# A change to a kernel

A Trainium2 kernel in raw Bass. Each change is traced through the code before it is run; then its result is given, and at the end why.

## The inputs

From the reference program:

~~~python
D_MODEL = 1024
BATCH = 1
SEQ = 256
DEPTH = 2
MLA_HEADS = 16
MLA_Q_RANK = 384
MLA_KV_RANK = 256
MLA_NOPE = 64
MLA_ROPE = 32
MLA_QK = MLA_NOPE + MLA_ROPE
MLA_V = 64
ROPE_THETA = 10000.0
Q_BLOCK = 128
GLA_HEADS = 4
GLA_DK = D_MODEL // 2 // GLA_HEADS
GLA_DV = D_MODEL // GLA_HEADS
GLA_GATE_RANK = 16
GLA_TAU = 16.0
GLA_CHUNK = 64
PEER_HEADS = 8
PEER_NKEYS = 128
PEER_EXPERTS = PEER_NKEYS * PEER_NKEYS
PEER_QDIM = 128
PEER_HALF = PEER_QDIM // 2
PEER_TOPK = 16
PEER_BLOCK = 128
NORM_EPS = 1e-6
N_MLA = (DEPTH + 1) // 2
N_GLA = DEPTH // 2
DEPTH_2 = 1
CHUNK = 64
D_CONV = 1024
CONV_WIDTH = 3
HEAD_DIM = 64
N_HEADS = 16
D_ATT = N_HEADS * HEAD_DIM
N_GROUPS = 4
EXPERTS_PER_GROUP = 8
N_EXPERTS = N_GROUPS * EXPERTS_PER_GROUP
TOP_K = 2
D_EXPERT = 512
MOE_BLOCK = 256
EPS = 1e-6
SPLITS = (D_CONV, D_CONV, D_CONV, D_ATT, D_ATT, D_ATT, N_HEADS, D_MODEL, D_MODEL)
D_IN_PROJ = sum(SPLITS)
_drawn_inputs = setup_inputs
def setup_inputs(seed=0):
    out = dict(first_inputs(seed))
    for name, value in second_inputs(seed + 1).items():
        if name != "x":
            out[name + "_2"] = value
    return out
def setup_inputs(seed=0):
    import zlib
    import numpy as np
    out = dict(_drawn_inputs(seed))
    spreads = {}
    factors = {'gla_b_g': 3.02, 'conv_b_2': 4.092, 'norm_final_g_2': 2.881}
    for name, (base, spread) in spreads.items():
        noise = np.random.default_rng([zlib.crc32(name.encode()), seed]).standard_normal(out[name].shape)
        drawn = base * np.exp(spread * noise) if base else spread * noise
        out[name] = __import__('jax').numpy.asarray(drawn.astype(out[name].dtype))
    for name, factor in factors.items():
        out[name] = (out[name] * factor).astype(out[name].dtype)
    return out
~~~

## The kernel

This version passes the check below. Parts that the changes do not touch are left out, as marked.

~~~python
import itertools
import numpy as np
import concourse.bass as bass
from concourse import mybir
from contextlib import ExitStack
P = 128
S, D = 256, 1024
NT = S // P
KD = D // P
BANK = 512
EPS = 1e-6
NEG = -1e30
QR, KVR, ROPE, NOPE, DV = 384, 256, 32, 64, 64
H, QK = 16, NOPE + ROPE
HALF = ROPE // 2
# ... lines 16 to 21 left out
FH, FD = 16, 64
# ... lines 23 to 35 left out
XB = 4
BEFORE = [("mla", 0), ("route", 0)]
BESIDE = [[("mla", 1), ("route", 1)], [("gla", 0), ("route", 2)], [("gla", 1), ("route", 3)], [("mix", 0)]]
AFTER = [("mix", 1), ("moe", 0)]
STAGES = BEFORE + [key for beside in BESIDE for key in beside] + AFTER
BETWEEN = {-1: ["gc0", "gc1"], 2: ["ga0", "ga1"], 5: ["yc0", "yc1"]}
LATER = {-1: ["later_cq", "later_ckv"], 1: ["later_q0"], 2: ["later_q1"], 3: ["later_q2"], 4: ["later_kv0"],
         5: ["later_kv1"], 6: ["later_kv2"]}
def attention_jobs(t, between={}):
    def other(g):
        jobs = between.get(g, [])
        return jobs if isinstance(jobs, list) else [jobs]
    jobs = [f"S{t}_0", f"S{t}_1"] + other(-1)
    for g in range(H // 2):
        jobs.append(f"T{t}_{g}")
        if g + 2 < H // 2:
            jobs.append(f"S{t}_{g + 2}")
        jobs += other(g) + [f"O{t}_{g}"]
    return jobs
def turned_jobs(t):
    return [f"oT{t}_0", f"oT{t}_1"]
def stage_jobs(stage, v):
    if stage == "mla":
        if v:
            return attention_jobs(1) + turned_jobs(1) + ["out0", "out1"]
        return (["x0", "x1", "down0", "down1", "later_x0", "later_x1", "later_down1", "cq", "ckv", "q0", "q1", "q2",
                 "kv0", "kv1", "kv2", "kv3", "later_down0"]
                + [f"qT{i}" for i in range(4)] + [f"kT{i}" for i in range(4)] + attention_jobs(0, LATER) + ["later_kv3"]
                + turned_jobs(0) + ["out0", "out1"] + [f"later_qT{i}" for i in range(4)])
    if stage == "route":
        if v == 0:
            return ["x0", "x1", "q0", "s0", "s1", "q1", "s2", "s3"] + [f"later_kT{i}" for i in range(4)]
        return ["x0", "x1", "q0", "q1"] + [f"s{i}" for i in range(4)]
    if stage == "gla":
        return ["x0", "x1", "q", "k", "v0", "v1", "r0", "r1", "low", "gate", "kd", "at", "kv00", "kv01", "kv10",
                "kv11", "o0", "o1", "oT0", "oT1", "out0", "out1"]
# ... lines 72 to 78 stand in the diff
def stage_steps(kind, stage, v):
    if kind == "dve":
        if stage == "mla":
            if v:
                return attention_order(1) + ["n1", "resid"]
            return (["xn", "cos_arg", "later_xn", "later_cos_arg", "lat", "qn", "kn", "later_lat"] + attention_order(0)
                    + ["n0", "later_qn", "resid"])
        if stage == "route":
            return (["xn", "later_kn", "shift0", "ready0"] if v == 0 else ["xn"]) + ["shift", "ready"]
        if stage == "gla":
            return ["xn", "abs", "b", "qd", "kd", "at", "state1", "on", "state2", "resid"]
        if stage == "mix":
            head = ["xn", "resid0"] if v else ["xn"]
            tail = ["rstd0", "m0", "m1", "xn0"] if v else ["m0", "m1"]
            return head + ["abs", "cum", "z", "convy"] + attention_order(v) + [f"n{v}"] + tail
        return ["resid1", "rstd1", "picked", "shift", "xn1", "keys", "sum0"]
    if stage == "mla":
        return ([] if v else ["trig", "later_trig"]) + [f"e{v}_{g}" for g in range(H // 2)]
    if stage == "route":
        return ["exp0", "exp"] if v == 0 else ["exp"]
    if stage == "gla":
        return ["exp", "ln", "eb", "ekd"]
    if stage == "mix":
        return ["exp", "ln"] + [f"e{v}_{g}" for g in range(H // 2)] + ["sig"]
    return ["exps", "square0"]
def number(lists):
    out, n = {}, 0
    for key in STAGES:
        for name in lists(*key):
            n += 1
            out[key + (name,)] = n
    return out
JOB = number(stage_jobs)
TWO_BANKS = {"mla": ["out"], "route": ["q"], "gla": ["v", "r", "out"],
         "mix": ["p", "cc", "cu", "cb", "q", "k", "v", "gc", "ga", "yc", "ya", "o"]}
PAIR_FIRST = ({key + (f"{m}0",) for key in STAGES if key not in (("mla", 0), ("route", 0)) for m in TWO_BANKS.get(key[0], [])}
              | {("gla", t, "q") for t in range(NT)})
def stage_banks(stage, v):
    alone = (stage, v) in (("mla", 0), ("mix", 1), ("moe", 0))
    return NB if alone else NB_ROWS
def banks():
    bank_of, before, used = {}, {}, [0] * NB
    for job, n in JOB.items():
        bank = min(range(stage_banks(*job[:2])), key=lambda b: used[b])
        bank_of[n], before[n] = bank, used[bank]
        used[bank] = n
    return bank_of, before
BANK_OF, BANK_BEFORE = banks()
STEP = {kind: number(lambda s, v, kind=kind: stage_steps(kind, s, v)) for kind in ("dve", "act")}
def stage_rows(stage, v):
    if stage == "mla":
        return {"S1_0": 2, "S1_1": 2, **{f"T1_{g}": 2 for g in range(H // 2)}, **{f"O1_{g}": 1 for g in range(H // 2)},
                "out0": 4, "out1": 4}
    if stage == "route":
        if v == 0:
            return {"later_kT3": FIRST_ROWS}
        done = FIRST_ROWS if v == 1 else 0
# ... lines 136 to 142 stand in the diff
    return {"x1": 2, "q": 3, "k": 3, "v0": 3, "v1": 3, "r0": 3, "r1": 3, "low": 1, "gate": 8, "kd": 1, "at": 1,
            "kv01": 1, "kv11": 3, "o1": 5, "oT1": 1, "out0": 3, "out1": 4}
PARTNER = {1: ("mla", 1), 2: ("gla", 0), 3: ("gla", 1)}
READY = 12
END = {1: P - READY, 2: P - READY - LAG - 1, 3: P - READY - LAG - 1}
FIRST_HEADS = 2
FIRST_STEPS, FIRST_PACE, FIRST_FAST = 3 * (PH - FIRST_HEADS), 2, 6
FIRST_BEFORE_SHIFT = FIRST_STEPS + FIRST_FAST * (FIRST_PACE - 1)
FIRST_ROWS = FIRST_BEFORE_SHIFT + 6
def v_ahead(n):
    return max(5, min(AHEAD, 5 + (n - FIRST_ROWS) // 2))
def gather_order():
    order, n = [("u", n) for n in range(RU)] + [("v", n) for n in range(RV)], RV
    for m in range(RU, NU):
        order.append(("u", m))
        while n < NU and n + v_ahead(n) <= m:
            order.append(("v", n))
            n += 1
    return order + [("v", m) for m in range(n, NU)]
def row_targets():
    out, n = [0] * len(JOB), 0
    for g, beside in enumerate(BESIDE):
        n = g * P + LAG + 1 if g else 0
        for key in ([("route", 0)] if g == 0 else []) + beside:
            more = stage_rows(*key)
            for name in stage_jobs(*key):
                n += more.get(name, 0)
                out[JOB[key + (name,)] - 1] = n
    return out
ROW_TARGET = row_targets()
SHARED = [NU - 1 - 2 * i for i in reversed(range(6))]
def summed(n):
    return n - sum(m < n for m in SHARED)
class Rows:
    def __init__(self, take):
        self.take, self.n = take, 0
    def one(self):
        self.take(self.n)
        self.n += 1
    def until(self, n):
        while self.n < n:
            self.one()
    def upto(self, job):
        self.until(ROW_TARGET[job - 1])
    def part(self, job, i, n):
        at = ROW_TARGET[job - 2]
        self.until(at + (ROW_TARGET[job - 1] - at) * i // n)
    def close(self, g):
        self.until((g + 1) * P + LAG + (1 if g < 3 else 0))
def stage_pieces(stage, v):
    def two(w, names, c0=0):
        return [(w, c0, BANK, names[0]), (w, c0 + BANK, BANK, names[1])]
    def pair(w, last, c0=0):
        return [(w, c0, 2 * BANK, last)]
    if stage == "mla":
        if v:
            return pair("mla_w_o", "out1")
        return ([("w_uq", i * BANK, BANK, f"later_q{i}") for i in range(3)]
                + [("w_ukv", 2 * i * BANK, 2 * BANK, f"later_kv{2 * i + 1}") for i in range(2)])
    if stage == "route":
        query = f"w_query{v // 2}"
        return [(f"ffn_gain{v // 2}", 0, D, "x1")] + (pair(query, "q1") if v else two(query, ["q0", "q1"]))
    if stage == "gla":
# ... lines 206 to 218 stand in the diff
def halves(what, c0, cols, last):
    if "gain" in what:
        return [(what, c0, cols, last, 0, 0)]
    k = depth(what)
    parts = -(-k * cols // PIECE)
    return [(what, c0, cols, last, i * k // parts, k // parts) for i in range(parts)]
PIECES = [(key, half) for key in STAGES for piece in stage_pieces(*key) for half in halves(*piece)]
def is_inner(n):
    what, _, _, _, k0, kn = PIECES[n][1]
    return "gain" not in what and k0 + kn < depth(what)
INNER = list(itertools.accumulate(int(is_inner(n)) for n in range(len(PIECES))))
def build(nc, a, out):
    f32, i32, u32 = mybir.dt.float32, mybir.dt.int32, mybir.dt.uint32
    ALU, ACT, AX = mybir.AluOpType, mybir.ActivationFunctionType, mybir.AxisListType
    X = AX.X
    ctx = ExitStack()
    with ctx:
        def sb(name, shape, dt=f32):
            return ctx.enter_context(nc.sbuf_tensor(name, shape, dt))
        def sem(name):
            return ctx.enter_context(nc.semaphore(name))
        h = sb("h", [P, NT, D])
        ident = sb("ident", [P, P])
        mask = sb("mask", [P, 2 * P])
        zeros, causal = mask[:, 0:P], mask[:, P:2 * P]
        ones = sb("ones", [P, P])
        before = sb("before", [P, P])
        chunk_causal = sb("chunk_causal", [P, CH])
        iota16 = sb("iota16", [P, PK])
        inv_freq = sb("inv_freq", [P, HALF])
        pos_i = sb("pos_i", [P, NT], i32)
        lat_gain = sb("lat_gain", [P, QR + KVR])
        qn_gain = sb("qn_gain", [P, QK])
# ... lines 252 to 258 left out
        b_forget = sb("b_forget", [FH, 1])
# ... lines 260 to 273 left out
        psum = ctx.enter_context(nc.psum_tensor("psum", [P, 8, BANK], f32))
# ... lines 275 to 333 left out
        x_qT, x_mT = carve(work, 6160, KD, P), carve(work, 6160, KD, P)
# ... lines 335 to 339 left out
        x_yc, x_out = carve(kept, 5120, D), carve(kept, 5120, D)
# ... lines 341 to 389 left out
        v_used = sem("v_used")
# ... lines 391 to 394 left out
        experts_added = sem("experts_added")
# ... lines 396 to 419 left out
        def job_bank(key, name):
            return psum[:, BANK_OF[JOB[key + (name,)]], :]
        def piece_source(what, c0, n, k0, kn):
            if what[:-1].endswith("_gain"):
                return a[what.split("_")[0] + "_norm_g"][int(what[-1]):int(what[-1]) + 1, :].to_broadcast([P, D])
            if what == "mix_gain":
                return a["norm_mix_g_2"].to_broadcast([P, D])
            w = {"w_down": a["mla_w_down"], "w_uq": a["mla_w_uq"], "w_ukv": a["mla_w_ukv"], "mla_w_o": a["mla_w_o"],
                 "gla_w_in": a["gla_w_in"], "gla_w_o": a["gla_w_o"], "w_in_2": a["w_in_2"],
                 "w_conv_out": a["w_conv_out_2"], "w_att_out": a["w_att_out_2"], "w_out": a["w_out_2"]}.get(what)
# ... lines 430 to 456 left out
        def _(sp):
# ... lines 458 to 479 left out
            def first_free(at):
                if at == 4:
                    sp.wait_ge(emptied, JOB[("mix", 1, "O1_7")])
                else:
                    turns = {5: (0,), 6: (1, 2), 7: (3, 4)}[at]
                    ends = [max(n for n in range(len(PIECES)) if slot_of(n) == s) for s in turns]
                    sp.wait_ge(emptied, max(JOB[("mix", 1, PIECES[n][1][3])] for n in ends))
# ... lines 487 to 528 left out
        def _(pool):
            pool.memset(ident[:], 0.0)
            pool.memset(causal, 0.0)
            pool.memset(ones[:], 1.0)
# ... lines 533 to 548 left out
            pool.affine_select(out=second, in_=ones[:, 0:CH], compare_op=ALU.is_ge, fill=0.0, base=CH,
# ... lines 550 to 581 left out
            pool.wait_ge(emptied, JOB[("mix", 1, "mT1")])
            pool.iota(e_iota, [[1, S]], base=0, channel_multiplier=0, allow_small_or_imprecise_dtypes=True).then_inc(e_iota_ready, 1)
        @block.vector
        def _(dve):
# ... lines 586 to 596 left out
            def got(key, name):
                last_got[0] = JOB[key + (name,)]
                rows_done.upto(last_got[0] - (0 if key + (name,) in PAIR_FIRST else 1))
                dve.wait_ge(emptied, last_got[0])
# ... lines 601 to 628 left out
            def attend(key, t, Sb, scale):
                w = (t + 1) * P
                for g in range(H // 2):
# ... lines 632 to 638 left out
                    more = mask[:, 2 * P - w:].unsqueeze(1).to_broadcast([P, 2, w])
# ... lines 640 to 679 left out
            def key_rope(t, lat):
# ... lines 681 to 686 left out
                x1, x2 = rope[:, 0:HALF], rope[:, HALF:]
                for j, (x, y) in enumerate(((x1, cos), (x2, sin), (x2, cos), (x1, sin))):
# ... lines 689 to 692 left out
            def query_norm(t, q):
# ... lines 694 to 699 left out
                x1, x2 = q[:, :, NOPE:NOPE + HALF], q[:, :, NOPE + HALF:QK]
                sin, cos = (m_trig[t][:, j, :].unsqueeze(1).to_broadcast([P, H, HALF]) for j in (2, 3))
                rope = m_rope if t == 0 else carve(work, 2048, 4, H, HALF)
                for j, (x, y) in enumerate(((x1, cos), (x2, sin), (x2, cos), (x1, sin))):
                    last = V_.tensor_tensor(rope[:, j], x, y, ALU.mult)
                link(last)
                V_.tensor_tensor(x1, rope[:, 0], rope[:, 1], ALU.subtract)
# ... lines 707 to 852 left out
            def row(n):
                if n >= P + LAG and (n - LAG) % P == 0:
                    add_experts((n - LAG) // P - 1)
                if n < NU:
                    g, r = n // P, n % P
                    tokens = psum[:, XB:XB + 2, :].rearrange("p a b -> p (a b)")
# ... lines 859 to 882 left out
            def add_experts(g):
                t = g % 2
                dve.wait_ge(v_used, summed((g + 1) * P))
                V_.tensor_tensor(h[:, t, :], h[:, t, :], psum[:, 6:8, :].rearrange("p a b -> p (a b)"),
# ... lines 887 to 890 left out
            def gla(t):
# ... lines 892 to 903 left out
                for hh in range(GH):
                    for c in range(2):
                        cs = slice(c * CH, (c + 1) * CH)
                        last = V_.tensor_tensor_scan(g_b[:, hh, cs], ones[:, 0:CH], g_z[:, hh, cs], 0.0, ALU.mult, ALU.add)
# ... lines 908 to 921 left out
                V("at", key)
                got(key, "kv01")
                kv = [x.rearrange("p (h v) -> p h v", h=GH) for x in g_kv]
                for hh in range(GH):
                    last = V_.scalar_tensor_tensor(g_mid[:, hh, :], g_state[:, hh, :], g_eb[:, hh, CH - 1:CH], kv[0][:, hh, :],
                                                   ALU.mult, ALU.add)
                link(last)
                V("state1", key)
                got(key, "o1")
                o3 = g_o.rearrange("p (h v) -> p h v", h=GH)
                sq = xn.rearrange("p (h v) -> p h v", h=GH)
                ss = small[:, 50:50 + GH]
                link(V_.tensor_tensor(sq, o3, o3, ALU.mult))
                part(1, 5)
                link(V_.tensor_reduce(ss, sq, X, ALU.add))
                part(2, 5)
                rstd(50, GH, GDV)
                part(3, 5)
                link(V_.tensor_tensor(o3, o3, ss.unsqueeze(2).to_broadcast([P, GH, GDV]), ALU.mult))
                link(V_.tensor_tensor(o3, o3, on_gain[:].unsqueeze(1).to_broadcast([P, GH, GDV]), ALU.mult))
                part(4, 5)
                link(V_.tensor_tensor(g_o, g_o, g_r, ALU.mult))
                V("on", key)
                for hh in range(GH):
                    last = V_.scalar_tensor_tensor(g_state[:, hh, :], g_mid[:, hh, :], g_eb[:, hh, P - 1:P], kv[1][:, hh, :],
                                                   ALU.mult, ALU.add)
                link(last)
                V("state2", key)
                got(key, "out1")
                link(V_.tensor_tensor(h[:, t, :], h[:, t, :], xn, ALU.add))
                V("resid", key)
            def mix(t):
                key = ("mix", t)
# ... lines 955 to 961 stand in the diff
                link(V_.scalar_tensor_tensor(x_nf[0:FH], x_f[0:FH], -1.0, x_f[0:FH], ALU.mult, ALU.max))
                V("abs", key)
                act_got(key, "ln", "f")
                if t == 0:
                    link(V_.memset(x_cum, 0.0))
                link(V_.scalar_tensor_tensor(x_f[0:FH], x_f[0:FH], 0.0, x_nf[0:FH], ALU.min, ALU.subtract))
                link(V_.tensor_tensor_scan(x_cum[0:FH, t * P:(t + 1) * P], ones[0:FH, :], x_f[0:FH],
                                           x_cum[0:FH, P - 1:P] if t else 0.0, ALU.mult, ALU.subtract))
                V("cum", key)
                if t == 0:
                    link(V_.memset(x_z[:, :, 0:2], 0.0))
                got(key, "cu1")
                link(V_.tensor_tensor(x_z[:, :, 2:], x_cc, x_cu, ALU.mult))
                V("z", key)
                got(key, "cb1")
                for i in range(3):
                    for c in range(KD):
                        if i == 0:
                            last = V_.tensor_scalar(x_acc[:, c, :], x_z[:, c, 0:P], conv_w[:, 0, c:c + 1], conv_b[:, c:c + 1],
                                                    ALU.mult, ALU.add)
                        else:
                            last = V_.scalar_tensor_tensor(x_acc[:, c, :], x_z[:, c, i:i + P], conv_w[:, i, c:c + 1],
                                                           x_acc[:, c, :], ALU.mult, ALU.add)
                    link(last)
                if t == 0:
                    V_.tensor_copy(x_z[:, :, 0:2], x_z[:, :, P:P + 2])
                link(V_.tensor_tensor(x_cb, x_cb, x_acc, ALU.mult))
                V("convy", key)
                attend(key, t, x_S, 1.0)
                divide(key, t, x_o)
                got(key, "yc1")
                dve.wait_ge(act_step, STEP["act"][key + ("sig",)])
                link(V_.tensor_tensor(x_yc, x_yc, x_gc, ALU.mult))
# ... lines 995 to 1018 left out
            def moe(v):
                key = ("moe", 0)
                for i in range(2):
                    cs = slice(i * BANK, (i + 1) * BANK)
                    got(("mix", 1), f"o{i}")
                    link(V_.tensor_tensor(h[:, 1, cs], h[:, 1, cs], x_out[:, cs], ALU.add))
# ... lines 1025 to 1083 left out
                def four(r, i, odd):
# ... lines 1085 to 1102 left out
                    V_.tensor_tensor(e_act.rearrange("q (j p) -> q p j", p=P), e_silu.rearrange("q (p j) -> q p j", p=P),
                                     psum[:, 7, :].rearrange("q (p j) -> q p j", p=P), ALU.mult).then_inc(e_act_ready, 1)
# ... lines 1105 to 1120 left out
                link(V_.tensor_tensor(h[:, 0, :], h[:, 0, :], psum[:, 0:2, :].rearrange("p a b -> p (a b)"), ALU.add))
                V("sum0", key)
                link(V_.tensor_tensor(h[:, 1, :], h[:, 1, :], psum[:, 2:4, :].rearrange("p a b -> p (a b)"), ALU.add))
# ... lines 1124 to 1132 left out
            run = {"mla": mla, "route": route, "gla": gla, "mix": mix, "moe": moe}
# ... lines 1134 to 1144 left out
        def _(act):
# ... lines 1146 to 1158 left out
            def table_for(func):
                A_.activation(small[:, 200:201], ones[:, 0:1], func)
# ... lines 1161 to 1338 left out
                        cs = slice(c * CH, (c + 1) * CH)
                        last = A_.activation(g_kd[:, hh, cs], g_b[:, hh, cs], ACT.Exp, scale=-1.0,
                                             bias=g_b[:, hh, (c + 1) * CH - 1:(c + 1) * CH])
                A("ekd", key, last)
                rows_done.upto(JOB[key + ("gate",)])
                copy(key, "kd", g_kdn)
                copy(key, "at", g_at, GH * CH)
                for c in range(2):
                    for i in range(2):
                        copy(key, f"kv{c}{i}", g_kv[c][:, i * BANK:(i + 1) * BANK])
                for i in range(2):
                    copy(key, f"o{i}", g_o[:, i * BANK:(i + 1) * BANK])
                for i in range(2):
                    copy(key, f"oT{i}", xT[:, 4 * i:4 * i + 4, :])
                for i in range(2):
                    copy(key, f"out{i}", xn[:, i * BANK:(i + 1) * BANK])
            def mix(t):
                key = ("mix", t)
                gates = iter(range(GANG))
                def row_major(name, dst, **how):
                    for i in range(2):
                        copy(key, f"{name}{i}", dst[:, i * BANK:(i + 1) * BANK], **how)
                def by_feature(name, dst, **how):
                    for i in range(2):
                        copy(key, f"{name}{i}", dst[:, 4 * i:4 * i + 4, :], **how)
                def first_gate():
                    if t:
                        load_matrix(act, 0, 0, 0, next(gates))
                def between(g):
                    if g == -1:
                        seen(key, "z")
                        row_major("gc", x_gc)
                    elif g == 2:
# ... lines 1372 to 1379 stand in the diff
                A("exp", key, A_.activation(x_nf[0:FH], x_nf[0:FH], ACT.Exp, scale=-1.0))
                act.wait_ge(act_step, STEP["act"][key + ("exp",)])
                A("ln", key, A_.activation(x_nf[0:FH], x_nf[0:FH], ACT.Ln, bias=1.0))
                by_feature("cc", x_cc)
                if t:
                    act.wait_ge(u_used, NU)
                    act.wait_ge(v_used, summed(NU))
                    act.wait_ge(v_taken, len(SHARED))
                first_gate()
                by_feature("cu", x_cu)
                first_gate()
                by_feature("cb", x_cb)
                first_gate()
                by_feature("q", x_qT, scale=FD ** -0.5)
                first_gate()
                by_feature("k", x_kT[:, :, t * P:(t + 1) * P])
                row_major("v", x_v[:, t, :])
                attend(key, t, x_S, x_pT, x_o, between)
                if t:
                    act.dma_start(e_router, a["w_router"].rearrange("(k p) n -> p k n", p=P)).then_inc(e_given, 16)
                    act.dma_start(e_gain, a["norm_ffn_g_2"].to_broadcast([P, D])).then_inc(e_given, 16)
                act.wait_ge(emptied, JOB[key + ("ga1",)])
                A_.activation(x_gc, x_gc, ACT.Sigmoid)
                A("sig", key, A_.activation(x_ga, x_ga, ACT.Sigmoid))
# ... lines 1404 to 1409 stand in the diff
                    table_for(ACT.Exp)
                    logits(key, 0)
            def turned_tokens(key, t):
                for i in range(2):
                    copy(key, f"x{t}{i}", e_X[:, t, :].rearrange("p (k n) -> p k n", k=KD)[:, 4 * i:4 * i + 4, :])
            def logits(key, t):
                act.wait_ge(dve_step, STEP["dve"][(("mix", 1), ("moe", 0))[t] + (f"rstd{t}",)])
                bank = job_bank(key, f"r{t}")
                empty(key, f"r{t}", (e_pg[:, t, 0:NG], bank[:, 0:NG], ACT.Copy, e_rstd[:, t:t + 1], None),
                      (e_lg[:, t, :], bank[:, 0:NG + NE], ACT.Copy, e_rstd[:, t:t + 1], None))
            def moe(v):
                key = ("moe", 0)
                turned_tokens(key, 1)
                logits(key, 1)
                seen(key, "shift")
                A_.activation(e_pg[:, :, 0:NG], e_pg[:, :, 0:NG], ACT.Exp)
                A("exps", key, A_.activation(e_top[:, :, 1:2], e_top[:, :, 1:2], ACT.Exp))
                copy(key, "rank", e_rank, 3 * NE)
                def four(r, i, odd):
                    n = r * QUADS + 2 * i + odd
                    for q in range(2):
                        act.wait_ge(e_X_filled, 2 * n + q + 1)
                        A_.activation(e_xT[:, 4 * q:4 * q + 4, :], psum[:, 4 + q, :].rearrange("p (a b) -> p a b", a=4),
                                      ACT.Copy).then_inc(e_X_read, 1)
                    act.wait_ge(e_gu_filled, 2 * n + 1)
                    A_.activation(e_silu, psum[:, 6, :], ACT.Silu).then_inc(e_silu_ready, 1)
                    act.wait_ge(e_turned, 2 * n + 1)
                    A_.activation(e_PwT, psum[:, 4, 0:NT * P].rearrange("p (a b) -> p a b", a=NT), ACT.Copy).then_inc(e_turned_read, 1)
                    act.wait_ge(e_turned, 2 * n + 2)
                    A_.activation(e_actT, psum[:, 6, :].rearrange("p (a b) -> p a b", a=F // P), ACT.Copy).then_inc(e_turned_read, 1)
                    for c in range(2):
                        act.wait_ge(e_y_filled, 2 * n + c + 1)
                        A_.activation(e_y[:, c * BANK:(c + 1) * BANK], psum[:, 4 + c, :], ACT.Copy).then_inc(e_y_read, 1)
# ... lines 1443 to 1451 left out
                                for odd in range(2):
                                    four(r, i, odd)
                            rounds_from(r + 1)
                rounds_from(1)
                seen(key, "sum0")
                A("square0", key, A_.activation(e_out[:, 0, :], h[:, 0, :], ACT.Square, accum_out=small[:, 70:71]))
            act.dma_start(pos_i[:, :], a["positions"]).then_inc(pos_here, 16)
            for dst, src in ((lat_gain[:, 0:QR], a["mla_g_q_lat"].to_broadcast([P, QR])),
                             (lat_gain[:, QR:], a["mla_g_kv_lat"].to_broadcast([P, KVR])),
                             (qn_gain[:, :], a["mla_g_qn"].to_broadcast([P, QK])),
                             (kn_gain[:, :], a["mla_g_kn"].to_broadcast([P, QK])),
                             (on_gain[:, :], a["gla_g_on"].to_broadcast([P, GDV])),
                             (b_gate[:, :], a["gla_b_g"]),
                             (w_g2[:, :], a["gla_w_g2"]),
                             (sub_keys[:, :, :], a["sub_keys"]),
                             (conv_w[:, :, :], a["conv_w_2"]),
                             (conv_b[:, :], a["conv_b_2"]),
                             (b_forget[:, :], a["b_forget_2"])):
                act.dma_start(dst, src).then_inc(loaded, 16)
            act.wait_ge(const_ready, 4)
            table_for(ACT.Sin)
            run = {"mla": mla, "route": route, "gla": gla, "mix": mix, "moe": moe}
            for stage, v in BEFORE:
                run[stage](v)
            for g, beside in enumerate(BESIDE):
                for stage, v in beside:
                    run[stage](v)
                rows_done.close(g)
            for stage, v in AFTER:
                run[stage](v)
            assert done_jobs == list(JOB), [x for x in zip(done_jobs, JOB) if x[0] != x[1]][:2]
            assert done_steps == list(STEP["act"]), [x for x in zip(done_steps, STEP["act"]) if x[0] != x[1]][:2]
        @block.tensor
        def _(pe):
            mm, tp = nc.tensor.matmul, nc.tensor.transpose
            done_jobs, piece = [], [0]
            def idle(n):
                for _ in range(n):
                    mm(psum[:, 7, 0:2 * P], ones[:], mask[:], start=True, stop=True)
            def seen(key, name):
                pe.wait_ge(dve_step, STEP["dve"][key + (name,)])
            def got(key, name):
                pe.wait_ge(emptied, JOB[key + (name,)])
            def open_bank(key, name):
                n = JOB[key + (name,)]
                if BANK_BEFORE[n]:
                    pe.wait_ge(emptied, BANK_BEFORE[n])
                return job_bank(key, name)
            def close(key, name, last):
                last.then_inc(filled, 1)
                done_jobs.append(key + (name,))
                rows_done.upto(JOB[key + (name,)])
            class Weight:
                def __init__(self):
                    while "gain" in PIECES[piece[0]][1][0]:
                        piece[0] += 1
                    what, c0 = PIECES[piece[0]][1][0:2]
                    self.parts, self.here = [], set()
                    while not self.parts or is_inner(self.parts[-1]):
                        assert PIECES[piece[0]][1][0:2] == (what, c0)
                        self.parts.append(piece[0])
                        piece[0] += 1
                def at(self, k):
                    n = next(n for n in reversed(self.parts) if PIECES[n][1][4] <= k)
                    if n not in self.here:
                        self.here.add(n)
                        pe.wait_ge(weights[n % NW], 16 * (n // NW + 1))
                    return piece_view(n)[:, k - PIECES[n][1][4], :]
                def read(self, k, last):
                    n = next((n for n in self.parts if sum(PIECES[n][1][4:6]) == k + 1), None)
                    if n is not None and is_inner(n):
                        last.then_inc(piece_read, 1)
            def transposes(key, name, sources):
                bank, at = open_bank(key, name), 0
                for s in sources:
# ... lines 1527 to 1532 left out
            def project(key, name, lhs, rhs, kn, cols):
                bank = open_bank(key, name)
                for k in range(kn):
                    last = mm(bank[:, 0:cols], lhs(k), rhs(k), start=k == 0, stop=k == kn - 1)
                close(key, name, last)
            def project_T(key, name, w, cols, x, n):
                bank = open_bank(key, name)
                for i, c0 in enumerate(cols):
                    for k in range(KD):
                        last = mm(bank[:, i * n:(i + 1) * n], w.at(k)[:, c0:c0 + P], x[:, k, :], start=k == 0, stop=k == KD - 1)
# ... lines 1543 to 1558 left out
            def pair(key, names, x, until=None):
                def step(w, k, i, bank):
                    return mm(bank, x[:, k, :], w.at(k)[:, i * BANK:(i + 1) * BANK], start=k == 0, stop=k == KD - 1)
                two_banks(key, names, step, until)
            def pair_T(key, names, x):
                def step(w, k, i, bank):
                    for c in range(4):
                        cs = slice((4 * i + c) * P, (4 * i + c + 1) * P)
                        last = mm(bank[:, c * P:(c + 1) * P], w.at(k)[:, cs], x[:, k, :],
# ... lines 1568 to 1570 left out
            def both(name):
                return [f"{name}{i}" for i in range(2)]
            def attend(key, t, score, Sb, pT, vals, other=lambda g: None):
# ... lines 1574 to 1581 left out
                for g in range(H // 2):
# ... lines 1583 to 1589 left out
                    for e in range(2):
                        for kt in range(t + 1):
                            c = e * (t + 1) + kt
                            last = mm(bank[:, e * DV:(e + 1) * DV], pT[:, g % 2, c * P:(c + 1) * P], vals(kt, heads_of(g)[e]),
# ... lines 1594 to 1599 left out
            def mla(t):
                key = ("mla", t)
                held = []
                def down(name, i, x):
                    c0, cols = ((0, BANK), (BANK, QR + KVR + ROPE - BANK))[i]
                    bank = open_bank(key, name)
                    for k in range(KD):
# ... lines 1607 to 1609 left out
                        last = mm(bank[:, 0:cols], x[:, k, :], p_down[:, k, c0:c0 + cols], start=k == 0, stop=k == KD - 1)
# ... lines 1611 to 1634 left out
                def score(g, banks, w):
                    for e in range(2):
                        hh = heads_of(g)[e]
                        q = m_qT[0:QK, hh, :] if t == 0 else l_qT[hh // 8][0:QK, hh % 8, :]
                        last = mm(banks[e], q, k_T[0:QK, hh, 0:w], start=True, stop=True)
# ... lines 1640 to 1642 left out
                if t == 0:
                    idle(11)
# ... lines 1645 to 1647 left out
                    got(key, "x1")
# ... lines 1649 to 1670 left out
                    idle(6)
# ... lines 1672 to 1682 left out
                if t:
                    pair(key, both("out"), m_oT)
# ... lines 1685 to 1693 left out
            def route(v):
                key, b = ("route", v), v % 2
                if v == 0:
                    idle(6)
# ... lines 1698 to 1701 left out
                got(key, "x1")
                def queries(i):
                    project_T(key, f"q{i}", Weight(), [c * P for c in range(4)], xT, P)
                def scores(i):
                    bank = open_bank(key, f"s{i}")
                    for j in range(4):
                        hh, c = 4 * (i // 2) + j, i % 2
                        half = slice(c * 64, (c + 1) * 64)
                        last = mm(bank[:, j * P:(j + 1) * P], r_qT[half, hh, :], sub_keys[half, v // 2, :], start=True, stop=True)
# ... lines 1711 to 1720 left out
                else:
                    pair_T(key, both("q"), xT)
# ... lines 1723 to 1725 left out
            def row(n):
# ... lines 1727 to 1737 left out
                for c in range(2):
                    last = mm(psum[:, 6 + c, :], diag[:, at % DIAGS, :], v_rows[:, n % RV, c * BANK:(c + 1) * BANK],
# ... lines 1740 to 1742 left out
            def gla(t):
# ... lines 1744 to 1747 left out
                got(key, "x1")
                pair_T(key, ["q", "k"], xT)
                for name in ("v", "r"):
                    pair(key, both(name), xT)
                w, bank = Weight(), open_bank(key, "low")
                for k in range(KD):
                    last = mm(bank[0:GR, 0:P], w.at(k), xT[:, k, :], start=k == 0, stop=k == KD - 1)
# ... lines 1755 to 1757 left out
                for hh in range(GH):
                    last = mm(bank[:, hh * P:(hh + 1) * P], w_g2[:, hh * GDK:(hh + 1) * GDK], g_low[0:GR, :], start=True, stop=True)
# ... lines 1760 to 1763 left out
                for hh in range(GH):
                    for c in range(2):
                        cs = slice(c * CH, (c + 1) * CH)
                        last = mm(bank[cs, hh * CH:(hh + 1) * CH], g_enb[:, hh, cs], g_qT[:, hh, cs], start=True, stop=True)
                close(key, "at", last)
                got(key, "kd")
                for c in range(2):
                    cs = slice(c * CH, (c + 1) * CH)
                    for i in range(2):
                        bank = open_bank(key, f"kv{c}{i}")
                        for e in range(2):
                            hh = 2 * i + e
                            last = mm(bank[:, e * GDV:(e + 1) * GDV], g_kdn[cs, hh, :], g_v[cs, hh * GDV:(hh + 1) * GDV],
                                      start=True, stop=True)
                        close(key, f"kv{c}{i}", last)
                seen(key, "state1")
                for i in range(2):
                    bank = open_bank(key, f"o{i}")
                    for e in range(2):
                        hh = 2 * i + e
                        for c in range(2):
                            cs = slice(c * CH, (c + 1) * CH)
                            dst = bank[cs, e * GDV:(e + 1) * GDV]
                            mm(dst, g_at[cs, hh, :], g_v[cs, hh * GDV:(hh + 1) * GDV], start=True, stop=False)
                            last = mm(dst, g_qT[:, hh, cs], (g_state, g_mid)[c][:, hh, :], start=False, stop=True)
                    close(key, f"o{i}", last)
                seen(key, "on")
                for i in range(2):
                    transposes(key, f"oT{i}", chunks(g_o, i))
                got(key, "oT1")
                pair(key, both("out"), xT)
            def mix(t):
                key = ("mix", t)
                def between(g):
                    if g == -1:
                        pair(key, both("gc"), x_xT)
                    elif g == 2:
                        pair(key, both("ga"), x_xT)
                    elif g == 5:
                        seen(key, "convy")
                        pair(key, both("yc"), x_cb)
                def score(g, banks, w):
                    for e, hh in enumerate(heads_of(g)):
                        half = slice(hh % 2 * FD, (hh % 2 + 1) * FD)
                        mm(banks[e], x_qT[half, hh // 2, :], x_kT[half, hh // 2, 0:w], start=True, stop=False)
                        pick = ident[:, hh:hh + 1].to_broadcast([P, P])
                        last = mm(banks[e], pick, x_cum[:, 0:w], start=False, stop=True)
# ... lines 1811 to 1818 stand in the diff
                got(key, "x1")
                w, bank = Weight(), open_bank(key, "f")
                for k in range(KD):
                    last = mm(bank[0:FH, 0:P], w.at(k), x_xT[:, k, :], start=k == 0, stop=k == KD - 1)
                close(key, "f", last)
                for name in ("cc", "cu", "cb", "q", "k"):
                    pair_T(key, both(name), x_xT)
                pair(key, both("v"), x_xT)
                got(key, "k1")
                seen(key, "cum")
                attend(key, t, score, x_S, x_pT, lambda kt, hh: x_v[:, kt, hh * FD:(hh + 1) * FD], between)
                turn(key, t, x_o)
                got(key, f"oT{t}_1")
                pair(key, both("ya"), x_oT)
                seen(key, "m0")
                transposes(key, "mT0", chunks(x_ya, 0))
# ... lines 1835 to 1840 stand in the diff
                    seen(key, "m1")
                    transposes(key, "mT1", chunks(x_ya, 1))
                    got(key, "mT1")
                pair(key, both("o"), x_mT, second_half)
                seen(key, "resid0")
                for i in range(2):
                    transposes(key, f"x0{i}", chunks(h[:, 0, :], i))
                logits(key, 0)
            def logits(key, t):
                got(key, f"x{t}1")
                x = e_X[:, t, :].rearrange("p (k n) -> p k n", k=KD)
                project(key, f"r{t}", lambda k: x[:, k, :], lambda k: e_router[:, k, :], KD, NG + NE)
            def moe(v):
                key = ("moe", 0)
                seen(key, "resid1")
                for i in range(2):
                    transposes(key, f"x1{i}", chunks(h[:, 1, :], i))
                logits(key, 1)
                idle(4)
                seen(key, "picked")
                bank = open_bank(key, "rank")
                mm(bank[:, 0:NE], before[:], e_A[:, 0, :], start=True, stop=True)
                mm(bank[:, NE:2 * NE], ones[:], e_A[:, 0, :], start=True, stop=False)
                mm(bank[:, NE:2 * NE], before[:], e_A[:, 1, :], start=False, stop=True)
                mm(bank[:, 2 * NE:3 * NE], ones[:], e_A[:, 0, :], start=True, stop=False)
                close(key, "rank", mm(bank[:, 2 * NE:3 * NE], ones[:], e_A[:, 1, :], start=False, stop=True))
                got(key, "rank")
                def four(r, i, odd):
                    n = r * QUADS + 2 * i + odd
                    first = isinstance(n, int) and n == 0
                    last_four = isinstance(n, int) and n == QUADS - 1
                    if first:
                        idle(4)
                    pe.wait_ge(e_P_made, n + 1)
                    for q in range(2):
                        for c in range(4):
                            for t in range(NT):
                                ch = 4 * q + c
                                last = mm(psum[:, 4 + q, c * P:(c + 1) * P], hn[:, t, ch * P:(ch + 1) * P], e_P[:, t, :],
                                          start=t == 0, stop=t == NT - 1)
                        last.then_inc(e_X_filled, 1)
                    for m in range(2):
                        e_here(pe, r, i, odd, m)
                        for k in range(KD):
                            if m == 0 and k % 4 == 0:
                                pe.wait_ge(e_X_read, 2 * n + k // 4 + 1)
                            for e in range(GANG):
                                cs = slice(e * SLOTS, (e + 1) * SLOTS)
                                last = mm(psum[cs, 6 + m, :], e_xT[:, k, cs], e_matrix(odd, m, e)[:, k, :],
# ... lines 1890 to 1892 left out
                    for t in range(NT):
                        last = tp(psum[:, 4, t * P:(t + 1) * P], e_Pw[:, t, :], ident[:])
                    last.then_inc(e_turned, 1)
                    pe.wait_ge(e_act_ready, n + 1)
                    for j in range(F // P):
                        last = tp(psum[:, 6, j * P:(j + 1) * P], e_act[:, j * P:(j + 1) * P], ident[:])
# ... lines 1899 to 1904 left out
                    for c in range(2):
                        if last_four and c == 1:
                            e_here(pe, r, i, odd, 2)
                        for j in range(F // P):
                            for e in range(GANG):
                                cs = slice(e * SLOTS, (e + 1) * SLOTS)
                                last = mm(psum[cs, 4 + c, :], e_actT[:, j, cs], e_matrix(odd, 2, e)[:, j, c * BANK:(c + 1) * BANK],
                                          start=j == 0, stop=j == F // P - 1)
                        last.then_inc(e_y_filled, 1)
                    for c in range(2):
                        pe.wait_ge(e_y_read, 2 * n + c + 1)
                        for t in range(NT):
                            last = mm(psum[:, 2 * t + c, :], e_PwT[:, t, :], e_y[:, c * BANK:(c + 1) * BANK],
# ... lines 1918 to 1932 left out
            run = {"mla": mla, "route": route, "gla": gla, "mix": mix, "moe": moe}
# ... lines 1934 to 1942 left out
def kernel(**inputs):
# ... lines 1944 to 1950 left out
    given = {
# ... lines 1952 to 1960 left out
        "norm_mix_g_2": x["norm_mix_g_2"][None], "w_in_2": x["w_in_2"],
# ... lines 1962 to 1979 left out
~~~

## The check

Each version is built for the chip and then run in the instruction-level simulator with its race detector on. The run must end, and the outputs must be finite and agree with the reference within bounds. A version can fail by a data race, a semaphore race, a deadlock, NaN or inf, wrong values, a read of memory that it has not written, or a refusal by the build. The simulator fills memory that was never written with NaN and refuses most reads of bytes that still belong to an earlier tile.

## Change 1, to the kernel above

~~~diff
--- before.py
+++ after.py
@@ -72,7 +72,7 @@
     if stage == "mix":
         jobs = (["x0", "x1", "f"] + [f"{m}{i}" for m in ("cc", "cu", "cb", "q", "k", "v") for i in range(2)]
                 + attention_jobs(v, BETWEEN) + turned_jobs(v) + ["ya0", "ya1", "mT0", "mT1"])
-        return ["p0", "p1"] + jobs + ["o0", "o1", "x00", "x01", "r0"] if v else jobs
+        return jobs + (["o0", "o1", "x00", "x01", "r0"] if v else ["p0", "p1"])
     return ["x10", "x11", "r1", "rank"]
 def attention_order(t):
     return [f"m{t}_{g}" for g in range(H // 2)]
@@ -136,7 +136,7 @@
         return {"x1": 2, "q0": 3, "q1": 2, "s0": 1, "s1": 14,
                 "s3": END[v] - done - sum(stage_rows(*PARTNER[v]).values()) - 22}
     if stage == "mix":
-        streamed = [m for m in TWO_BANKS["mix"] if m not in ("p", "o")]
+        streamed = [m for m in TWO_BANKS["mix"] if m != "o"]
         return {"x1": 2, "f": 2, "oT0_1": 2, "mT1": 2,
                 **{f"{m}{i}": 4 for m in streamed for i in range(2)},
                 **{f"T0_{g}": 2 for g in range(H // 2)}, **{f"O0_{g}": 1 for g in range(H // 2)}}
@@ -206,13 +206,12 @@
         return ([("attn_gain1", 0, D, "x1")] + pair("gla_w_in", "k") + pair("gla_w_in", "v1", 2 * BANK)
                 + pair("gla_w_in", "r1", 4 * BANK) + [("gla_w_in", 6 * BANK, GR, "low")] + pair("gla_w_o", "out1"))
     if stage == "mix":
-        out = pair("w_out", "p1") if v else []
-        out += [("mix_gain", 0, D, "x1"), ("w_in_2", 6 * D, FH, "f")]
+        out = [("mix_gain", 0, D, "x1"), ("w_in_2", 6 * D, FH, "f")]
         for m, c in (("cc", D), ("cu", 2 * D), ("cb", 0), ("q", 3 * D), ("k", 4 * D), ("v", 5 * D),
                      ("gc", 6 * D + FH), ("ga", 7 * D + FH)):
             out += pair("w_in_2", f"{m}1", c)
         out += pair("w_conv_out", "yc1") + pair("w_att_out", "ya1")
-        return out + pair("w_out", "o1") if v else out
+        return out + pair("w_out", "o1" if v else "p1")
     return []
 def depth(what):
     return {"w_uq": QR // P, "w_ukv": KVR // P}.get(what, KD)
@@ -955,7 +954,7 @@
                 norm(h[:, t, :], x_xn, gain_piece())
                 V("xn", key)
                 if t:
-                    got(key, "p1")
+                    got(("mix", 0), "p1")
                     link(V_.tensor_tensor(h[:, 0, :], h[:, 0, :], x_out, ALU.add))
                     V("resid0", key)
                 got(key, "f")
@@ -1372,8 +1371,6 @@
                         row_major("ga", x_ga)
                     elif g == 5:
                         row_major("yc", x_yc)
-                if t:
-                    row_major("p", x_out)
                 by_feature("x", x_xT)
                 empty(key, "f", (x_f[0:FH], job_bank(key, "f")[0:FH, 0:P], ACT.Identity, 1.0, b_forget[:, :]))
                 seen(key, "abs")
@@ -1404,6 +1401,8 @@
                 by_feature(f"oT{t}_", x_oT)
                 row_major("ya", x_ya)
                 by_feature("mT", x_mT)
+                if t == 0:
+                    row_major("p", x_out)
                 if t:
                     row_major("o", x_out)
                     turned_tokens(key, 0)
@@ -1811,8 +1810,7 @@
                     return last
                 if t:
                     pe.wait_ge(u_used, NU)
-                    got(("mix", 0), "mT1")
-                    pair(key, both("p"), x_mT)
+                    idle(14)
                 seen(key, "xn")
                 for i in range(2):
                     transposes(key, f"x{i}", chunks(x_xn, i))
@@ -1835,6 +1833,8 @@
                 if t == 0:
                     seen(key, "m1")
                     transposes(key, "mT1", chunks(x_ya, 1))
+                    got(key, "mT1")
+                    pair(key, both("p"), x_mT)
                     return
                 got(key, "mT0")
                 def second_half():
~~~

### Trace

1. The hunks in order.
- `stage_jobs`: `p0`, `p1` move from the head of ("mix",1) to the tail of ("mix",0).
- `stage_rows`: `p` joins `streamed`, so each `p` job carries 4 rows.
- `stage_pieces`: the `w_out` pieces for `p` move to the tail of mix 0.
- Vector mix(1): `got(("mix", 0), "p1")`, then the read of `x_out` into `h[:, 0, :]`.
- Scalar: the copies of `p` into `x_out` move to the end of mix(0).
- Tensor, mix(1): after `pe.wait_ge(u_used, NU)`, the wait on `mT1` and `pair(key, both("p"), x_mT)` go, and `idle(14)` comes in.
- Tensor, mix(0): `got(key, "mT1")` and the `p` pair are added before `return`.

2. Job numbering. STAGES has ("mix",0) immediately before ("mix",1). `p0` and `p1` therefore keep their global numbers: last of mix 0 instead of first of mix 1. The `emptied` and `filled` thresholds that name a job do not shift. Tensor order is mT0, mT1, p0, p1; scalar order is mT, then p. Both match the job list, and nothing is skipped.

3. Pieces. `pair("w_out", "p1")` stood just before `("mix_gain", ...)` of mix 1 and now ends mix 0's list. The flattened PIECES order is identical, with ("mix",0,"p1") a valid job. In mix(0) the tensor engine builds `Weight()` for ya and then for p, in that order. `first_free` looks up ("mix",1,name) for the last piece in each slot. Whether those last pieces are all late ones rests on `slot_of`, which is left out, but the order it sees is unchanged.

4. Row counts. Before: ten streamed names times 2 times 4 = 80; x1, f, oT0_1, mT1 = 8; T0_g 16; O0_g 8; total 112. After: 120. Group 3 starts at 3*128+LAG+1 = 385+LAG, so it ends at 505+LAG. `close(3)` runs to 512+LAG, so the targets do not overrun the group. No vector `got` of `p1` lies inside mix(0); the vector engine completes these rows in `close(3)`, and its later `got` finds n already past the target. None of its waits there names a `p` job, and the printed lines show no cycle.

5. Could `x_out` overwrite live data? `x_yc` and `x_out` are both `carve(kept, 5120, D)`. The vector steps m0 and m1 precede the transposes of `x_ya`; the tensor engine sees both steps before mT0 and mT1. The scalar copies of p wait for p's fills, which follow `got(key, "mT1")`. The uses of yc by m0/m1 are over by then. In mix(1), the scalar engine writes yc only after `seen(key, "z")` in `between(-1)`, and z follows resid0 on the vector engine. The moved buffer is safe.

6. `x_mT` and `x_qT` share work 6160. The p matmuls read `x_mT`; the scalar engine writes q of mix(1) only after its own p copies, which waited for the fills. The new vector wait for p1 is on `emptied`, so the copies have landed before `h[:, 0, :]` takes `x_out`. This closes too.

7. Banks for p. `stage_banks("mix",0)` gives NB_ROWS, the set used beside the rows, and `open_bank` waits on the previous user. In the old code p0 and p1 were mix(1) jobs with NB banks. `u_used` at NU is a natural guard for reusing banks XB and XB+1, the tokens that `row` reads. The first x transposes come behind `seen(key, "xn")`. The job banks are ordered.

8. What does the new `idle(14)` touch? `idle` is `mm(psum[:, 7, 0:2 * P], ones[:], mask[:], start=True, stop=True)`, fourteen writes of bank 7, columns 0..255, all partitions. Bank 7 is also half of the expert sum: tensor `row` accumulates with `mm(psum[:, 6 + c, :], diag..., v_rows...)`, c = 1 being bank 7.

9. Who reads that sum for the last group? `add_experts(3)` has t = 1, does `dve.wait_ge(v_used, summed(512))`, and reads `psum[:, 6:8, :]` into `h[:, 1, :]`. SHARED holds 501, 503, ..., 511, so summed(512) = 506. This read cannot begin before the tensor engine finishes its last accumulated v row. For groups 0..2 it is called from row n = 128(g+1)+LAG. For group 3, `close(3)` stops after n = 511+LAG, so it runs after those rows, its call being in a left-out line before the norm of `h[:, 1, :]`.

10. Does a wait put idle behind that read? The tensor engine does its last v rows in `close(3)`, then meets `pe.wait_ge(u_used, NU)`. By name and by its use beside `v_used`, that counts u rows read, through n = 511. The v rows trail them by LAG, so it can be full before the last v matmul and says nothing about `add_experts(3)`. The next vector wait is `seen(key, "xn")`, which would cover the read, but it stands after `idle(14)`. The removed `got(("mix", 0), "mT1")` was no cover either. `experts_added` exists, but no printed wait on it stands between group 3 and idle; lines 1727-1737 and 1934-1942 are left out.

11. By hand: v row 510 completes, `v_used` reaches 506, and the vector engine starts reading banks 6 and 7. The tensor engine, with `u_used` already 512, issues idle at once into bank 7. The Trainium skill's PSUM page says that a tensor write and a vector read on one bank and quadrant at once raise PSUM_COLLISION, and that a `start` matmul overwrites. The loss would reach columns 512..767 of `h[:, 1, :]`, but the unordered pair itself comes first.

12. Other idles: those in mla(0) and route(0) precede expert accumulation, while `idle(4)` in moe stands after `seen(key, "resid1")`, past the expert read. Neither shows that bank 7 is free at the new place.

13. Weighing: renumbering, pieces, rows, `x_out` and `x_mT` all close. The open place is idle's write of bank 7 against the vector read of the last expert sum, ordered by no printed line. The forecast is a data race on PSUM bank 7, with the remaining doubt in the left-out run loop of the tensor engine.

Verdict before the run: it fails with a data race (chance of passing: 30 in 100).

### Result

The version failed with a data race.

~~~text
PsumBankConflict: PSUM bank conflict (core 0): DVE READ(psum) and the earlier PE WRITE(psum) both use PSUM bank 7, partitions 0-31, and nothing orders them: the earlier instruction is PE instruction #2597 and engine DVE is only synchronized with PE instructions through #2583.
Prior Instruction I-16223 :  PE Matmult out=[dt.float32@psum_set+3584:[[4096, 128], [1, 256]]] in=[dt.float32@mask_set:[[256, 128], [1, 256]], dt.float32@ones_set:[[128, 128], [1, 128]]] start_tensor_calc=True stop_tensor_calc=True tile_size=(128, 128) tile_position=(0, 0) 
Current Instruction I-8784 : DVE TensorTensor wait:S[v_used]>=506 out=[dt.float32@h_set+1024:[[2048, 128], [1, 1024]]] in=[dt.float32@h_set+1024:[[2048, 128], [1, 1024]], dt.float32@psum_set+3072:[[4096, 128], [1, 1024]]] op=AluOpType.add  update:S[experts_added]++1
~~~

## Trying a fix

Steps 8 to 11 found it: DVE's add waiting for `v_used` >= 506 reads bank 7, unordered with PE #2597, a matmul of `idle(14)`. The repair tried here puts that add's completion, the fourth `experts_added` increment, before `idle(14)`; a wait there keeps the change.

~~~diff
--- before.py
+++ after.py
@@ -1811,4 +1811,5 @@
                 if t:
                     pe.wait_ge(u_used, NU)
+                    pe.wait_ge(experts_added, len(BESIDE))
                     idle(14)
                 seen(key, "xn")
~~~

The add itself raises `experts_added`, and one add per group makes four, so PE enters `idle(14)` only after the last read of banks 6 and 7. The add needs only v rows that PE has already issued, so no cycle shows, provided that its left-out call precedes every vector wait on a mix(1) job. What remains is a different count in left-out lines, or a fault in the moved `p` jobs that this conflict hid. Chance of passing: 88 in 100.

The patched version passed the check.

The run confirms that four increments of `experts_added` arrive and that the wait closes no cycle; the patched version was not run on a chip. It cures the fault: the first filler now follows the read. Given up is the overlap of `idle(14)` with that add. The call for group 3 stands on a left-out line, as the try allows.

## Why change 1 failed

The rule is the Trainium skill's, from its PSUM page: two engines on one bank and quadrant at once collide, and a `first_mm` matmul overwrites. Before the change no filler stood there: the tensor engine went on to the `p` pair, whose banks `open_bank` handed out, and then to `seen(key, "xn")`. A chip could be harmed, by PSUM_COLLISION or by lost sums (not run).

The trace in hindsight. The forecast was right. Steps 8 to 11 decided it and hold: the idle target, the reader, the missing wait, then the overlap. Step 5 is loose: m0 is seen before mT0 and m1 before mT1, not both before each; mT1 precedes the p matmuls, so its conclusion holds. The result settles step 10's doubt about left-out lines: none orders the idles after the last expert read. Steps 3, 7 and 9 also leaned on left-out lines (`slot_of`, `NB_ROWS`, the call for group 3). The patched version keeps the moved `p` jobs unchanged, and the simulator accepted them there.

To carry over. When filler matmuls are added to keep the tensor engine busy, treat each as a real PSUM write: find the last access by another engine, read or write, to its bank in the quadrants that it writes, and something that orders the filler after that access, be it a tensor-engine wait on the access itself or on a later step that implies it. The next access by another engine must likewise be ordered after the filler.
